# A change to a kernel

A Trainium2 kernel in raw Bass. Each change is traced through the code before it is run; then its result is given, and at the end why.

## The inputs

From the reference program:

~~~python
D_MODEL = 1024
BATCH = 1
SEQ = 512
DEPTH = 1
HEAD_DIM = 64
D_MIX = D_MODEL
D_CONV = D_MIX // 2
D_ATTN = D_MIX - D_CONV
N_HEADS = D_ATTN // HEAD_DIM
CONV_WIDTH = 3
DILATED_BRANCHES = ((128, 1), (512, 4), (2048, 16))
BLOCK = 128
D_FF = ((-(-8 * D_MODEL // 3) + 255) // 256) * 256
D_IN = 3 * D_CONV + 3 * D_ATTN
EPS = 1e-6
SSM_WIDTH = D_MODEL // 2
SSM_GROUP = 16
SSM_GROUPS = SSM_WIDTH // SSM_GROUP
SSM_STATE = 64
SSM_CHUNK_MAX = 512
DT_MIN = 1e-3
DT_MAX = 1e-1
ATTN_HEADS = 8
ATTN_WIDTH = ATTN_HEADS * HEAD_DIM
IDX_HEADS = 8
IDX_DIM = 64
IDX_SCALE = (IDX_HEADS * IDX_DIM) ** -0.5
TOPK_MAX = 256
Q_BLOCK = 128
RMS_EPS = 1e-6
IN_WIDTHS = (
    SSM_WIDTH,
    SSM_WIDTH,
    ATTN_WIDTH,
    HEAD_DIM,
    HEAD_DIM,
    ATTN_WIDTH,
    IDX_HEADS * IDX_DIM,
    IDX_DIM,
    IDX_HEADS,
    D_MODEL,
    D_MODEL,
)
IN_COLS = sum(IN_WIDTHS)
IN_SPLITS = tuple(int(s) for s in np.cumsum(IN_WIDTHS)[:-1])
_drawn_inputs = setup_inputs
def setup_inputs(seed=0):
    out = dict(first_inputs(seed))
    for name, value in second_inputs(seed + 1).items():
        if name != "x":
            out[name + "_2"] = value
    return out
def setup_inputs(seed=0):
    import zlib
    import numpy as np
    out = dict(_drawn_inputs(seed))
    spreads = {}
    factors = {'norm_g_2': 8.0,
     'b_mod_2': 8.0,
     'a_re_2': 64.0,
     'a_im_2': 64.0,
     'b_re_2': 64.0,
     'b_im_2': 64.0,
     'c_re_2': 64.0,
     'c_im_2': 64.0,
     'log_dt_2': 64.0,
     'b_glu_2': 57.596}
    for name, (base, spread) in spreads.items():
        noise = np.random.default_rng([zlib.crc32(name.encode()), seed]).standard_normal(out[name].shape)
        drawn = base * np.exp(spread * noise) if base else spread * noise
        out[name] = __import__('jax').numpy.asarray(drawn.astype(out[name].dtype))
    for name, factor in factors.items():
        out[name] = (out[name] * factor).astype(out[name].dtype)
    return out
~~~

## The kernel

This version passes the check below. Parts that the changes do not touch are left out, as marked.

~~~python
import concourse.bass as bass
from concourse import mybir
from contextlib import ExitStack
import numpy as np
F32 = mybir.dt.float32
F32R = mybir.dt.float32r
I32 = mybir.dt.int32
ALU = mybir.AluOpType
ACT = mybir.ActivationFunctionType
AX = mybir.AxisListType
P = 128
S = 512
TB = S // P
# ... lines 14 to 18 left out
HD = 64
NPAIR = 4
# ... lines 21 to 24 left out
GONE = -3e38
# ... lines 26 to 50 left out
N_AB = N_AT + 8
N_O2 = N_AB + 8
N_END = N_O2 + KD
# ... lines 54 to 59 stand in the diff
W_ARE, W_AIM, W_LDT = 0, 16, 32
NV2 = 48
C_ID, C_DG, C_BD, C_M1, C_END = 0, 128, 256, 384, 896
# ... lines 63 to 73 left out
class Steps:
    def __init__(self, eng, sem):
        self.eng, self.sem, self.base, self.k, self.i, self.per = eng, sem, 0, 0, None, 0
    def mark(self, ins):
        ins.then_inc(self.sem, 1)
        self.k += 1
        return self.k
    def need(self, k=None):
        k = self.k if k is None else k
        self.eng.wait_ge(self.sem, self.base + k if self.i is None else self.i * self.per + (self.base + k))
# ... lines 84 to 88 left out
def program(nc, io):
# ... lines 90 to 94 left out
    with ExitStack() as ctx:
        base = (nc.sbuf_base + 63) // 64 * 64
        top = [base]
        def at(name, shape, dt=F32, off=None):
            size = 4 * int(np.prod(shape[1:]))
            if off is None:
                off = top[0]
                top[0] += (size + 31) // 32 * 32
            return nc.alloc_sbuf_tensor_at(name, shape, dt, offset=off)
        def sem(name):
            return ctx.enter_context(nc.semaphore(name))
        PB = [ctx.enter_context(nc.psum_tensor(f"bank{b}", [P, S], F32)) for b in range(8)]
        SB, TBANK, OB = (PB[4], PB[5], PB[6], PB[2]), (PB[6], PB[2], PB[4], PB[5]), PB[7]
# ... lines 108 to 123 left out
        mx, nmx, rs, rinv = (at(n, [P, 8]) for n in ("mx", "nmx", "rs", "rinv"))
# ... lines 125 to 128 left out
        ident, diag, bdones = cst[:, C_ID:C_DG], cst[:, C_DG:C_BD], cst[:, C_BD:C_M1]
# ... lines 130 to 135 left out
        (qraw, kraw, vT, u_s, sqq, sqk, rq, rk, cv, yc, sqc, yo, sqa) = (
            at(n, [P, S], F32, A0 + 2048 * j) for j, n in enumerate(names))
# ... lines 138 to 159 left out
        B0 = A0 + 90112
        L = at("L", [P, 2, CB[4]], F32, B0)
        pT = at("pT", [P, 2, CB[4]], F32, B0 + 10240)
        qn, kn = at("qn", [P, S], F32, B0 + 20480), at("kn", [P, S], F32, B0 + 22528)
        vtok = at("vtok", [P, TB, P], F32, B0 + 24576)
        score, work = at("score", [P, CB[4]], F32, B0 + 26624), at("work", [P, CB[4]], F32, B0 + 31744)
        relu_b = [at(f"relu{s}", [P, S], F32, B0 + 36864 + 2048 * s) for s in range(3)]
        ybL = at("ybL", [P, KH, S], F32R, B0 + 31744)
        r1, gt, ut, sg, a32, sqx = (at(n, [P, S], F32, B0 + 26624 + 2048 * j) for j, n in
                                    enumerate(("r1", "gt", "ut", "sg", "a32", "sqx")))
        ss1 = at("ss1", [P, S], F32, B0 + 38912)
        sq2 = (sg, a32, sqx, ss1, at("sq24", [P, S], F32, B0 + 40960), gt, ut, at("sq27", [P, S], F32, B0 + 20480))
        mtr = at("mtr", [P, D], F32, B0)
# ... lines 173 to 181 stand in the diff
        et = [at(f"et{j}", [P, NCH // 2, NC // 2], F32, B0 + 8192 + 2048 * j) for j in range(4)]
        bdg = at("bdg", [P, 2, NCH, GX], F32, B0)
        cTt = at("cTt", [P, 2, NCH, GX], F32, B0 + 16384)
        braw, craw = at("braw", [P, 2, NCH, GP], F32, B0 + 20480), at("craw", [P, 2, KH, NST], F32, B0 + 22528)
        dskp = at("dskp", [P, NCH, GX], F32, B0 + 22528)
        aw, am = at("aw", [P, 2, NCH, CH], F32, B0 + 24576), at("am", [P, 2, NCH, CH], F32, B0 + 25088)
        ta, tb = at("ta", [P, NCH, CH, GX], F32, B0 + 8192), at("tb", [P, NCH, CH, GX], F32, B0 + 26624)
        kbt = at("kbt", [P, CH, P], F32, B0 + 8192)
        xaP = [at("xaP0", [P, S], F32, B0 + 18432), at("xaP1", [P, S], F32, B0 + 24576)]
        yg = [at("yg0", [P, S], F32, B0 + 18432), at("yg1", [P, S], F32, B0 + 24576)]
        thg = at("thg", [P, S], F32, B0 + 24576)
        t1, t2, t3, t4, gr, gi = (
            at(n, [P, S], F32, B0 + 2048 * j) for j, n in enumerate(("t1", "t2", "t3", "t4", "gr", "gi")))
# ... lines 195 to 198 left out
        vt2 = at("vt2", [P, TB, HD], F32, B0 + 43008)
        wtok = at("wtok", [P, TB, 8], F32, B0 + 44032)
        assert top[0] <= nc.sbuf_usable_end and A0 % 2048 == 0
        x_in = [sem(f"x_in{t}") for t in range(TB)]
        cst_in, mask_in, glu_full, vec_in, vecp_in, svec_in, s5_in, out_done = (
            sem(n) for n in ("cst_in", "mask_in", "glu_full", "vec_in", "vecp_in", "svec_in", "s5_in", "out_done"))
        w_full = [sem(f"w_full{s}") for s in range(2)]
        hi_done, lo_done = sem("hi_done"), sem("lo_done")
        slot_used = sem("slot_used")
        gfree = [sem(f"gfree{s}") for s in range(2)]
        m_full = [sem(f"m_full{s}") for s in range(2)]
        m_used = sem("m_used")
        vstep, astep, pstep = sem("vstep"), sem("astep"), sem("pstep")
        pe_pre, vec_cp, init_v, init_p = (sem(n) for n in ("pe_pre", "vec_cp", "init_v", "init_p"))
        r0d, xt_mm, xt_done, sqa_rdy, sqd_rdy, tok_ln, tok_rs, tok_nw, xna, xnd, xn_mm, h1h, h1_done, vec_rdy, s5_cv = (
# ... lines 214 to 220 stand in the diff
        ssum, ssm, rr, rc_mean, xsq_rdy, ss_used, sq_pair = (
            sem(n) for n in ("ssum", "ssm", "rr", "rc_mean", "xsq_rdy", "ss_used", "sq_pair"))
        x1_rdy, x1h, x1l = sem("x1_rdy"), sem("x1h"), sem("x1l")
        sg_rdy, a32_rdy, ah_rdy, a_done, dn_done = (sem(n) for n in ("sg_rdy", "a32_rdy", "ah_rdy", "a_done", "dn_done"))
        pw_rdy, e_out, wk_rdy, wk_mm = sem("pw_rdy"), sem("e_out"), sem("wk_rdy"), sem("wk_mm")
        cv_split = sem("cv_split")
        sq2_rdy, sq2_sum, sq2_used, h2f, h2h, h2_done = (
            sem(n) for n in ("sq2_rdy", "sq2_sum", "sq2_used", "h2f", "h2h", "h2_done"))
        trig_a, trig_r = sem("trig_a"), sem("trig_r")
        kb_cp = sem("kb_cp")
        kdup, s5_tr, rot_rdy = (sem(n) for n in ("kdup", "s5_tr", "rot_rdy"))
        d_in, w_rdy, kb_mm, kb_ev, dsk_rdy, t_rdy, wt_mm, wt_ev, xp_rdy, u_rdy, ua_rdy, ya_cp = (
            sem(n) for n in ("d_in", "w_rdy", "kb_mm", "kb_ev", "dsk_rdy", "t_rdy", "wt_mm", "wt_ev", "xp_rdy", "u_rdy", "ua_rdy",
                             "ya_cp"))
        kv_tr, kv_ev, ix_ready, relu_rdy, r_used = (sem(n) for n in ("kv_tr", "kv_ev", "ix_ready", "relu_rdy", "r_used"))
        bu_done, bu_free, h_rdy, y_mm, yg_rdy, ya_h, ya_done = (
            sem(n) for n in ("bu_done", "bu_free", "h_rdy", "y_mm", "yg_rdy", "ya_h", "ya_done"))
        e_full = [sem(f"e_full{s}") for s in range(2)]
        e_used = sem("e_used")
        th_rdy, y2h, y2_done, ybh, yb_done = (
            sem(n) for n in ("th_rdy", "y2h", "y2_done", "ybh", "yb_done"))
        mg_rdy, mgh, mg_done = sem("mg_rdy"), sem("mgh"), sem("mg_done")
        x3_rdy, xf_rdy, xf_tr, ot_done, r_fin = (sem(n) for n in ("x3_rdy", "xf_rdy", "xf_tr", "ot_done", "r_fin"))
        oh_mm, x3h, xfh, xfh_tr, oth, grh, fs_mm, f_ln, f_rs = (
            sem(n) for n in ("oh_mm", "x3h", "xfh", "xfh_tr", "oth", "grh", "fs_mm", "f_ln", "f_rs"))
        fin = [sem(f"fin{t}") for t in range(TB)]
        def wait(eng, s, v):
            if not (isinstance(v, int) and v <= 0):
                eng.wait_ge(s, v)
# ... lines 250 to 256 left out
            def next(self, k=2):
                s = Slot(0)
                s.par, s.n, s.half, s.gf = self.par, self.n + k, self.half + k // 2, self.gf + k // 2
                return s
        def settled(eng):
# ... lines 262 to 267 stand in the diff
        @block.sync
        def _(sp_):
            sp_.dma_start(cst[:], consts[:, 0:C_M1]).then_inc(cst_in, 16)
# ... lines 271 to 274 left out
            def load(s, src, width=P, shape=KD):
                wait(sp_, lo_done, s.n - 1)
# ... lines 277 to 315 left out
            def at_(i, last):
                s = Slot(N_AT + 1, 0, 2, i)
                wait(sp_, lo_done, s.n - 1)
# ... lines 319 to 338 left out
        def _(pool):
# ... lines 340 to 345 left out
                    pool.dma_start(row1[r:r + 1, e * HD:(e + 1) * HD], v).then_inc(vecp_in, 16)
            g.memset(macc[:], 0.0)
            g.memset(ssc[:], 0.0)
# ... lines 349 to 361 stand in the diff
                ins = g.tensor_copy(wkL[:, s, :], wL[s][:, (KD - 1) * P:KD * P].bitcast(F32))
            ins.then_inc(wk_rdy, 1)
            pool.wait_ge(pv, 2 * NPAIR)
# ... lines 365 to 367 left out
            mod_loads(NPAIR - 1)
            pool.wait_ge(pw_rdy, 1)
            st = Steps(pool, pstep)
            with pool.Fori(0, 2) as i:
# ... lines 372 to 374 left out
                for k in range(TL):
# ... lines 376 to 384 left out
                    last = st.mark(g.tensor_tensor(m[3], s, wc, ALU.mult))
# ... lines 386 to 451 left out
        def _(pe):
            mm = nc.tensor.matmul
            def transposes(dst, srcs, idn=ident):
                for t, src in enumerate(srcs):
                    m, kk = src.shape[1], src.shape[0]
                    ins = nc.tensor.transpose(dst[0:m, t * P:t * P + kk], src, idn[0:kk, 0:kk])
                return ins
# ... lines 459 to 466 left out
            def project(s, m=P, each=None, halves=None):
                wait(pe, gfree[s.par], s.gf)
# ... lines 469 to 479 left out
            def project_two(first, each, late, ahead, between=None):
                def blocks(s, ks):
                    sl = Slot(first, s)
                    if ks[0] == 0:
                        wait(pe, gfree[s], sl.gf)
                        pe.wait_ge(lo_done, sl.n + 1)
                    for k in ks:
# ... lines 487 to 489 left out
                        ins = mm(PB[s][:], blk(wL[s], k), hH[:, k, :], start=False, stop=(k == KD - 1),
                                 skip_group_check=True)
# ... lines 492 to 496 left out
                if between is not None:
                    between()
                blocks(1, range(ahead, KD))
            def scores(a, q, k, bs=range(TB)):
                for b in bs:
                    for hh in range(2):
                        r = slice(HD * hh, HD * hh + HD)
                        u = 2 * b + hh
                        pe.wait_ge(sc_free, a * 8 + (u + 1))
                        mm(SB[u % 4][:, 0:P * (b + 1)], q[r, blkc(b)], k[r, 0:P * (b + 1)],
                           start=True, stop=True).then_inc(sc_ready, 1)
            def split_score(o, b, q, k, kl):
# ... lines 509 to 538 stand in the diff
                    for t in ts:
                        ins = transposes(PB[k][:, t * P:(t + 1) * P], [x_n[:, t, k * P:(k + 1) * P]])
                    if done:
# ... lines 542 to 551 left out
            nc.tensor.transpose(PB[7][:, 0:NV1], row1[0:NV1, :], ident[0:NV1, 0:NV1]).then_inc(pe_pre, 1)
# ... lines 553 to 564 left out
            def head_sums(a, ks):
                freed(pe, ks)
                pe.wait_ge(sc_free, a * 8 + 4)
                settled(pe)
                lo, hi = slice(0, HD), slice(HD, P)
                for e, sq, rows in ((0, sqq, (lo, hi)), (1, sqk, (hi, lo))):
                    for r, c in zip(rows, (lo, hi)):
                        ins = mm(SB[e][c, :], ones[r, c], sq[r, :], start=True, stop=True, skip_group_check=True)
                    ins.then_inc(ss_mm, 1)
            def mix(i, last):
# ... lines 575 to 585 stand in the diff
                    for s in range(2):
                        pe.wait_ge(gfree[s], Slot(N_WO, s).gf)
                        out_half(s, 0, 0, KH - 1)
                    for s in range(2):
                        out_half(s, 0, KH - 1)
# ... lines 591 to 597 stand in the diff
                sl = Slot(N_WO, d)
                pe.wait_ge(lo_done, sl.n + 1)
                o = WB[d % 3][half]
                for k in range(k0, k1):
# ... lines 602 to 618 left out
            nc.tensor.transpose(PB[5][:, 0:NV2], row2[0:NV2, :], ident[0:NV2, 0:NV2]).then_inc(pe_pre, 1)
# ... lines 620 to 638 left out
            pe.wait_ge(o_free, NPAIR + 1)
# ... lines 640 to 715 left out
            def chunk_in(j):
                pe.wait_ge(u_rdy, j + 1)
                pe.wait_ge(ua_rdy, j + 1)
                wait(pe, bu_free, j)
# ... lines 720 to 723 left out
            def chunk_out(j):
                pe.wait_ge(h_rdy, j + 1)
                wait(pe, yg_rdy, j)
# ... lines 727 to 732 left out
            def keys_two():
                for s in range(2):
                    sl = Slot(N_KV, s)
                    wait(pe, gfree[s], sl.gf)
# ... lines 737 to 755 left out
            transposes(PB[7], [kvraw[:, blkc(b)] for b in range(TB)]).then_inc(kv_tr, 1)
            freed(pe, Slot(N_KV, 1))
            transposes(PB[2], [kiraw[0:NKI, blkc(b)] for b in range(TB)]).then_inc(kv_tr, 1)
# ... lines 759 to 765 left out
            for i in range(NPAIR):
# ... lines 767 to 770 left out
                for hh in range(2):
                    for b in range(1, TB):
                        u = 3 * hh + b - 1
                        pe.wait_ge(relu_rdy, i * 6 + (u + 1))
                        split_score(SB[u % 3], b, qx[hh], kx, kxL).then_inc(ix_ready, 1)
# ... lines 776 to 797 left out
            def att(i, last, begun=True):
                sl = Slot(N_AT + 1, 0, 2, i)
                pe.wait_ge(gfree[1], sl.gf)
                glu = [(2 * k + e, yaH[:, k, :], yaL[:, k, :], PB[1 + 2 * e][:], k == 0, k == KH - 1)
                       for e in range(2) for k in range(KH)]
                if begun:
                    products(sl, glu[:2], False)
                    scores(i + NPAIR, qn, kn, range(2, TB))
# ... lines 806 to 808 left out
                if not last:
                    project(Slot(N_AT + 1, 1, 2, i))
                else:
                    pe.wait_ge(gfree[0], Slot(N_AB).gf)
                    pe.wait_ge(y2_done, KH - 1)
# ... lines 814 to 820 stand in the diff
            att(0, False, False)
            with pe.Fori(1, NPAIR - 1) as i:
                att(i, False)
# ... lines 824 to 826 left out
            pe.wait_ge(gfree[1], Slot(N_AB, 1).gf)
# ... lines 828 to 831 left out
            with pe.Fori(1, KD // 2) as i:
                for s in range(2):
                    sl = Slot(N_AB, s, 2, i)
                    pe.wait_ge(gfree[s], sl.gf)
                    products(sl, ab_terms(s, 0, range(KH)) + ab_terms(s, 1, range(KH)))
            def to_tokens(i):
                for s in range(2):
                    pe.wait_ge(xf_rdy, i * 2 + (s + 1))
                    wait(pe, ot_done, i * 2 + 1)
                    transposes(TBANK[s], [(t3, t4)[s][:, blkc(b)] for b in range(TB)]).then_inc(xf_tr, 1)
# ... lines 842 to 848 left out
            def last_half(s, h):
                sl = Slot(N_O2, KD - 2 + s)
                if h == 0:
                    pe.wait_ge(gfree[s], sl.gf)
# ... lines 853 to 859 left out
            def half_tokens(s, h):
                pe.wait_ge(xfh, 2 * h + s + 1)
                pe.wait_ge(ot_done, KD - 1)
                wait(pe, oth, 2 * h)
                transposes(TBANK[s][:, half(h)], [(t3, t4)[s][:, blkc(b)] for b in (2 * h, 2 * h + 1)]).then_inc(xfh_tr, 1)
# ... lines 865 to 881 left out
        def _(act):
            A = nc.scalar.activation
            def copy(o, i_, scale=1.0):
                return A(o, i_, ACT.Copy, scale=scale)
            def split_hi(s):
                act.wait_ge(w_full[s.par], s.half * 16 + 16)
                wait(act, slot_used, s.n - 1)
                copy(wH[s.par][:], raw[s.par][:]).then_inc(hi_done, 1)
# ... lines 890 to 917 left out
            for j in range(2):
                act.wait_ge(x_in[2 * j + 1], 16)
                wait(act, sqa_rdy, j)
# ... lines 921 to 930 left out
            def qkv(first, i, a, between=None):
                s = [Slot(first, j, 6, i) for j in range(3)]
                wait(act, qn_rdy, a * 2)
                wait(act, ss_mm, a * 2)
                for sl, dst, sq in ((s[0], qraw, sqq), (s[1], kraw, sqk)):
                    used(sl)
                    copy(dst[:], PB[sl.par][:])
                    if sq is sqq:
                        A(sq[:], PB[sl.par][:], ACT.Square).then_inc(gfree[sl.par], 1)
                    else:
                        A(sq[HD:P, :], PB[sl.par][0:HD, :], ACT.Square)
                        A(sq[0:HD, :], PB[sl.par][HD:P, :], ACT.Square).then_inc(gfree[sl.par], 1)
                    split_hi(sl.next())
                if between is not None:
# ... lines 945 to 951 stand in the diff
                    A(r[:], SB[e][:], ACT.Ln, bias=epst[:, 0:1], scale=1.0 / HD).then_inc(ss_rd, 1)
                    act.wait_ge(ss_rd, a * 2 + (e + 1))
                    A(r[:], r[:], ACT.Exp, scale=-0.5).then_inc(rs_rdy, 1)
            def softmax(a):
                for hh in range(2):
                    act.wait_ge(nm, a * 2 + (hh + 1))
                    for b in range(TB):
                        c = 4 * hh + b
# ... lines 960 to 989 stand in the diff
                split_hi(gb.next())
                freed(act, gb)
                A(sqc[:], yc[:], ACT.Square)
                A(dyn(mixH, i), yc[:], ACT.Identity, scale=vec[:, bass.ds(i + V_GCONV, 1)]).then_inc(ych, 1)
                act.wait_ge(vtr, i + 1)
                copy(vtok[:].rearrange("p b n -> p (b n)"), PB[3][:]).then_inc(vt_done, 1)
# ... lines 996 to 1003 stand in the diff
                act.wait_ge(pv, i * 2 + 2)
                copy(yo[:], OB[:])
                A(sqa[:], OB[:], ACT.Square)
                A(dyn(mixH, i + KH), OB[:], ACT.Identity, scale=vec[:, bass.ds(i + V_GATT, 1)]).then_inc(o_free, 1)
            def dyn(t, k):
                return t[:, k, :] if isinstance(k, int) else t[:, bass.ds(k, 1), :].rearrange("p k t -> p (k t)")
            for s, n in ((t_free, 4), (ych, 1), (o_free, 1)):
                for _ in range(n):
                    act.nop().then_inc(s, 1)
# ... lines 1013 to 1046 left out
            def gate(i):
# ... lines 1048 to 1053 left out
                copy(dyn(aH, i), a32[:]).then_inc(ah_rdy, 1)
# ... lines 1055 to 1075 left out
            copy(kbt[:], PB[2][:].rearrange("p (i n) -> p i n", i=CH)).then_inc(kb_cp, 1)
            def w_evac(half):
                for b in range(4):
                    act.wait_ge(wt_mm, 4 * half + b + 1)
                    r = 8 * half + 2 * b
                    copy(s5M[:, r:r + 2].rearrange("p r e n -> p (r e n)"), PB[3 + b][:]).then_inc(wt_ev, 1)
            w_evac(0)
            xa = Slot(N_XA)
            for d in range(KD):
                act.wait_ge(h2f, d + 1)
                A(hH[:, d, :], (sg, a32)[d % 2][:], ACT.Identity, bias=mod[:, d:d + 1]).then_inc(h2h, 1)
                if d == 4:
                    act.wait_ge(w_full[0], xa.half * 16 + 16)
                    act.wait_ge(slot_used, N_DN + KF)
                    copy(wxH[:], raw[0][:]).then_inc(hi_done, 1)
            kv, ki = Slot(N_KV, 0), Slot(N_KV, 1)
            used(kv)
            copy(kvraw[:], PB[0][:]).then_inc(gfree[0], 1)
            used(ki)
            split_hi(ki.next())
            copy(kiraw[0:NKI, :], PB[1][0:NKI, :]).then_inc(gfree[1], 1)
            act.wait_ge(kb_mm, 2)
            copy(s5T[:, :, CH - 1, :], PB[7][:].rearrange("p (r x) -> p r x", x=GX)).then_inc(kb_ev, 1)
            act.wait_ge(gfree[1], Slot(N_KV, 1).gf + 1)
            copy(kx[0:HD, :], kiraw[0:HD, :])
            copy(kx[HD:P, :], kiraw[0:HD, :]).then_inc(kx_hi, 1)
            def xa_evac(j):
# ... lines 1103 to 1106 left out
                copy(xaP[j % 2][:], PB[s.par][:]).then_inc(xp_rdy, 1)
                act.wait_ge(xp_rdy, j + 1)
                act.nop().then_inc(gfree[s.par], 1)
# ... lines 1110 to 1118 left out
            copy(vt2[:], PB[7][:].rearrange("p (b n) -> p b n", b=TB)[:, :, HD:2 * HD]).then_inc(kv_ev, 1)
            act.wait_ge(kv_tr, 2)
            copy(wtok[:], PB[2][:].rearrange("p (b n) -> p b n", b=TB)[:, :, HD:HD + 8]).then_inc(kv_ev, 1)
# ... lines 1122 to 1125 left out
            for _ in range(3):
                act.nop().then_inc(relu_rdy, 1)
            def chunk_gelu(j):
# ... lines 1129 to 1131 left out
                A(yg[j % 2][:], OB[:], ACT.Gelu_apprx_tanh).then_inc(yg_rdy, 1)
            for i in range(NPAIR):
                q, z = Slot(N_IX, 0, 2, i), Slot(N_IX, 1, 2, i)
                used(q)
                wait(act, ix_ready, i * 6 + 1)
                copy(qx[0][0:HD, :], PB[0][0:HD, :])
                copy(qx[1][HD:P, :], PB[0][HD:P, :]).then_inc(qx_hi, 1)
                split_hi(q.next())
                used(z)
                for hh in range(2):
                    for b in range(1, TB):
                        u = 3 * hh + b - 1
                        act.wait_ge(ix_ready, i * 6 + (u + 2))
# ... lines 1145 to 1147 left out
                A(dyn(szb, i), PB[1][:], ACT.Silu).then_inc(gfree[1], 1)
# ... lines 1149 to 1151 left out
            for j in range(KH):
                s = Slot(N_ZA, j)
                used(s)
                A(sza[:, j, :], PB[s.par][:], ACT.Silu).then_inc(gfree[s.par], 1)
# ... lines 1156 to 1158 left out
            for j in range(KH):
                act.wait_ge(ya_cp, j + 1)
                copy(yaH[:, j, :], yaF[:, j, :]).then_inc(ya_h, 1)
            load_set(0)
            def gate(s, dst):
                used(s)
                A(dst, PB[s.par][:], ACT.Tanh, scale=0.5).then_inc(gfree[s.par], 1)
# ... lines 1166 to 1172 left out
            copy(qn[:], PB[0][:], HD ** -0.5).then_inc(gfree[0], 1)
# ... lines 1174 to 1181 left out
            def att(i, last):
                s = Slot(N_AT + 1, 0, 2, i)
                used(s)
                if not last:
                    act.wait_ge(glu_full, i * 16 + 32)
                split_hi(s.next())
                A(thg[:], PB[3][:], ACT.Tanh, bias=hbg[:, bass.ds(i, 1)], scale=0.5).then_inc(th_rdy, 1)
                if not last:
# ... lines 1190 to 1196 stand in the diff
                    split_hi(t.next())
                act.wait_ge(o_free, i + (NPAIR + 1) + 1)
                copy(dyn(ybH, i), dyn(szb, i)).then_inc(ybh, 1)
                if not last:
# ... lines 1201 to 1204 left out
            with act.Fori(0, KD // 2) as i:
# ... lines 1206 to 1209 left out
                for e in range(2):
                    act.wait_ge(mg_rdy, i * 2 + (e + 1))
                    copy(dyn(hH, i * 2 + e), dyn(tga, i * 2 + e), 0.5).then_inc(mgh, 1)
# ... lines 1213 to 1254 left out
        def _(dve):
            v = nc.vector
            TT, TS, STT = v.tensor_tensor, v.tensor_scalar, v.scalar_tensor_tensor
            MU, AD, SU = ALU.mult, ALU.add, ALU.subtract
# ... lines 1259 to 1264 left out
            def split_lo(s):
                dve.wait_ge(hi_done, s.n + 1)
                TT(wL[s.par][:], raw[s.par][:], wH[s.par][:].bitcast(F32), SU).then_inc(lo_done, 1)
# ... lines 1268 to 1277 left out
            for s, n in ((sc_free, 4), (m_used, 3), (r_used, 3), (ot_done, 1)):
                for _ in range(n):
                    dve.nop().then_inc(s, 1)
# ... lines 1281 to 1288 left out
            def token_scale(j):
# ... lines 1290 to 1295 left out
                dve.nop().then_inc(tok_nw, 1)
            def token_norm(t):
                TS(x_n[:, t, :], x_tok[:, t, :], sm[:, 4 + t:5 + t], None, MU).then_inc(xnd, 1)
# ... lines 1299 to 1314 left out
            TS(vec[:, V_GQ:V_GQ + 1], vec[:, V_GQ:V_GQ + 1], HD ** -0.5, None, MU).then_inc(vec_rdy, 1)
# ... lines 1316 to 1355 left out
            def angles():
                th, n, r, t = par(2), par(9), par(4), par(10)
                seq(lambda: TT(th, aim, par(0), MU),
# ... lines 1359 to 1363 left out
                    lambda: TS(r, th, PI, -PI, ALU.min, ALU.max),
                    lambda: TS(par(5), th, TWO_PI / 4, None, AD),
                    lambda: TS(t, par(5), PI, -TWO_PI, ALU.is_gt, MU),
                    lambda: TT(par(5), par(5), t, AD),
                    lambda: TS(par(5), par(5), PI, -PI, ALU.min, ALU.max))
                need()
                v.tensor_copy(par(3), par(5)).then_inc(trig_r, 1)
            def qk_norm(a):
                dve.wait_ge(rs_rdy, a * 2 + 1)
# ... lines 1373 to 1390 stand in the diff
                        between()
                    b, hh = u // 2, u % 2
                    dve.wait_ge(sc_ready, a * 8 + (u + 1))
                    settled(dve)
                    v.tensor_tensor_reduce(L[:, hh, CB[b]:CB[b + 1]], SB[u % 4][:, 0:P * (b + 1)], masks[b], 1.0,
# ... lines 1396 to 1402 stand in the diff
                    need()
                    for b in range(TB):
# ... lines 1405 to 1410 stand in the diff
                    wait(dve, m_used, i * 6 + m + 1)
                    o = macc[:, (m % 3) * D:(m % 3 + 1) * D]
                    STT(o, mraw[m % 2][:], col(csil, i * 2 + m // 3), o, MU, AD).then_inc(m_used, 1)
# ... lines 1414 to 1430 stand in the diff
                need()
                TS(cv[:], cuP[:, 2:S + 2], col(vec, i + (V_CONV + 8)), None, MU).then_inc(gfree[gc.par], 1)
                split_lo(gc.next())
# ... lines 1434 to 1437 left out
                used(gb)
                need()
                wait(dve, ych, i + 1)
# ... lines 1441 to 1449 stand in the diff
                mark(STT(dyn(mixL, i), yc[:], col(vec, i + V_GCONV), dyn(mixH, i).bitcast(F32), MU, SU))
# ... lines 1451 to 1459 stand in the diff
                    dve.nop().then_inc(rc_mean, 1)
                    dve.wait_ge(rr, 1)
                    need(newton(rc[:], nt1[:], nt2[:]))
                else:
                    split_lo(Slot(3, 3, 6, i).next())
                    mod_rows(i, range(2, 4))
                    split_lo(Slot(3, 4, 6, i).next())
                    mod_rows(i, range(4, 6))
                    split_lo(Slot(3, 5, 6, i).next())
                dve.wait_ge(o_free, i + 2)
                mark(TT(ssa[:], ssa[:], sqa[:], AD))
                mark(STT(dyn(mixL, i + KH), yo[:], col(vec, i + V_GATT), dyn(mixH, i + KH).bitcast(F32), MU, SU))
                if last:
                    need()
                    dve.nop().then_inc(ssum, 1)
# ... lines 1475 to 1503 left out
            for d in range(KD):
# ... lines 1505 to 1509 left out
                TT(wo2[d % 2][:], oa[:], ra[:], MU).then_inc(gfree[sl.par], 1)
# ... lines 1511 to 1528 left out
            def gate(i):
                g_, u_ = Slot(N_FF, 0, 2, i), Slot(N_FF, 1, 2, i)
                used(g_)
                TT(gt[:], PB[0][:], r1[:], MU).then_inc(gfree[0], 1)
# ... lines 1533 to 1535 left out
                TT(ut[:], PB[1][:], r1[:], MU).then_inc(gfree[1], 1)
# ... lines 1537 to 1541 left out
                TT(dyn(aL, i), a32[:], dyn(aH, i).bitcast(F32), SU).then_inc(a_done, 1)
# ... lines 1543 to 1622 left out
            def c_blocks():
# ... lines 1624 to 1631 left out
                dve.nop().then_inc(s5_cv, 1)
# ... lines 1633 to 1672 left out
            chores = {
# ... lines 1674 to 1676 left out
                9: lambda: (dve.wait_ge(slot_used, N_DN + 8), joined(s5W, 0, SU)),
# ... lines 1678 to 1691 left out
            dve.nop().then_inc(w_rdy, 1)
# ... lines 1693 to 1701 left out
            dve.nop().then_inc(sq2_sum, 1)
# ... lines 1703 to 1712 left out
            for d in range(KD):
                wait(dve, h2_done, d - 1)
# ... lines 1715 to 1719 left out
            TT(wxL[:], raw[0][:], wxH[:].bitcast(F32), SU).then_inc(lo_done, 1)
# ... lines 1721 to 1726 left out
            v.tensor_copy(kn[HD:P, :], kvraw[0:HD, :]).then_inc(kdup, 1)
            dve.wait_ge(kx_hi, 1)
            TT(kxL[0:HD, :], kiraw[0:HD, :], kx[0:HD, :].bitcast(F32), SU)
            TT(kxL[HD:P, :], kiraw[0:HD, :], kx[0:HD, :].bitcast(F32), SU).then_inc(kdup, 1)
# ... lines 1731 to 1822 left out
            masks = [score[:, CB[b]:CB[b + 1]] for b in range(TB)]
# ... lines 1824 to 1967 left out
~~~

## The check

Each version is built for the chip and then run in the instruction-level simulator with its race detector on. The run must end, and the outputs must be finite and agree with the reference within bounds. A version can fail by a data race, a semaphore race, a deadlock, NaN or inf, wrong values, a read of memory that it has not written, or a refusal by the build. The simulator fills memory that was never written with NaN and refuses most reads of bytes that still belong to an earlier tile.

## Change 1, to the kernel above

~~~diff
--- before.py
+++ after.py
@@ -54,6 +54,7 @@
 SQ_ADDED = 4
 CB = [0, 128, 384, 768, 1280]
 OFF = [0, 512, 896, 1152, 1280]
+NB = 10
 V_GMIX, V_CONV, V_GCONV, V_GATT, V_GFFN, V_C, V_NG, V_BMOD, V_BGLU, V_DSK, V_FG, V_GQ, V_GK = \
     0, 8, 20, 24, 28, 36, 44, 52, 76, 84, 88, 96, 97
 NV1 = 98
@@ -173,9 +174,8 @@
         wxH, wxL = at("wxH", [P, 1024], F32R, A0 + 32768), at("wxL", [P, 1024], F32R, A0 + 36864)
         wkH, wkL = at("wkH", [P, 2, P], F32R, A0 + 28704), at("wkL", [P, 2, P], F32R, A0 + 29728)
         mred, mfold = at("mred", [P, 96], F32, B0 + 4096), at("mfold", [32, 3, 96], F32, B0 + 4608)
-        q1 = [at(f"q1{e}", [P, S], F32R, B0 + 26624 + 2048 * e) for e in range(2)]
-        k1 = [at(f"k1{e}", [P, S], F32R, B0 + 30720 + 2048 * e) for e in range(2)]
-        k1L = [at(f"k1L{e}", [P, S], F32R, B0 + 34816 + 2048 * e) for e in range(2)]
+        turned = at("turned", [P, TB, 2 * NB, 32], F32, B0 + 26624)
+        pTd = at("pTd", [P, TB, 2 * NB, 32], F32, B0 + 10240)
         qx = [at("qx0", [P, S], F32R, B0 + 20480), at("qx1", [P, S], F32R, B0 + 12288)]
         kx, kxL = at("kx", [P, S], F32R, B0 + 14336), at("kxL", [P, S], F32R, B0 + 16384)
         eb = at("eb", [P, 2, NCH // 2, NC], F32, B0)
@@ -214,7 +214,8 @@
             sem(n) for n in ("r0d", "xt_mm", "xt_done", "sqa_rdy", "sqd_rdy", "tok_ln", "tok_rs", "tok_nw", "xna", "xnd",
                              "xn_mm", "h1h", "h1_done", "vec_rdy", "s5_cv"))
         ss_mm, ss_rd, rs_rdy, qn_rdy = (sem(n) for n in ("ss_mm", "ss_rd", "rs_rdy", "qn_rdy"))
-        q_hi, q_lo, qx_hi, kx_hi = (sem(n) for n in ("q_hi", "q_lo", "qx_hi", "kx_hi"))
+        qx_hi, kx_hi, turn_rdy, turn_in, turn_used = (
+            sem(n) for n in ("qx_hi", "kx_hi", "turn_rdy", "turn_in", "turn_used"))
         vtr, vt_done, ych = sem("vtr"), sem("vt_done"), sem("ych")
         sc_ready, sc_free, nm, ex, pn = (sem(n) for n in ("sc_ready", "sc_free", "nm", "ex", "pn"))
         tr_mm, t_free, pv, o_free, yo_rdy = (sem(n) for n in ("tr_mm", "t_free", "pv", "o_free", "yo_rdy"))
@@ -262,6 +263,10 @@
             eng.nop(nofuse=True)
         def freed(eng, s):
             eng.wait_ge(gfree[s.par], s.gf + 1)
+        def places(hh, qb):
+            return slice(1 + qb, 1 + qb + 5 * qb + 1, 5) if hh == 0 else slice(5 * qb, 6 * qb + 1)
+        def place_of(hh, kb):
+            return slice(5 * kb + 1 + kb, 5 * kb + 1 + TB) if hh == 0 else slice(6 * kb, 5 * (TB - 1) + kb + 1, 5)
         def blk(t, k):
             return t[:, k * P:(k + 1) * P]
         block = ctx.enter_context(nc.Block())
@@ -349,13 +354,22 @@
             g.memset(ssa[:], 0.0).then_inc(init_p, 1)
             pool.wait_ge(xnd, TB - 1)
             pool.dma_start(mask1[:], consts[:, C_M1:C_END]).then_inc(mask_in, 16)
-            def mod_loads(i):
+            def turned_moves(a):
+                pool.wait_ge(turn_rdy, 2 * TB * (a + 1))
+                pool.wait_ge(turn_used, a + 1)
+                settled(pool)
+                for q in range(TB):
+                    pool.dma_start(pTd[:, q].rearrange("p b c -> p (b c)"),
+                                   turned[32 * q:32 * q + 32].rearrange("p j b c -> p j (b c)")).then_inc(turn_in, 16)
+            def mod_loads(i, between=None):
                 for m in range(6):
+                    if m == 2 and between is not None:
+                        between()
                     pool.wait_ge(m_used, i * 6 + (m + 2))
                     pool.dma_start(mraw[m % 2][:], w_mod_2[0][bass.ds(i * (2 * P) + (m // 3) * P, P),
                                                              (m % 3) * D:(m % 3 + 1) * D]).then_inc(m_full[m % 2], 16)
             with pool.Fori(0, NPAIR - 1) as i:
-                mod_loads(i)
+                mod_loads(i, lambda: turned_moves(i))
             pool.wait_ge(lo_done, N_WO + 2)
             for s in range(2):
                 g.tensor_copy(wkH[:, s, :], wH[s][:, (KD - 1) * P:KD * P].bitcast(F32))
@@ -509,30 +523,37 @@
                 n = P * (b + 1)
                 mm(o[:, 0:n], q[:, blkc(b)], k[:, 0:n], start=True, stop=False)
                 return mm(o[:, 0:n], q[:, blkc(b)], kl[:, 0:n], start=False, stop=True)
-            def split_scores(a):
-                for hh in range(2):
-                    for b in range(TB):
-                        pe.wait_ge(sc_free, a * 8 + (4 * hh + b + 1))
-                        split_score(SB[b], b, q1[hh], k1[hh], k1L[hh]).then_inc(sc_ready, 1)
             def blkc(b):
                 return slice(b * P, (b + 1) * P)
-            def attend(a, v, vcol):
+            def attend_turned(a, v, vcol):
+                pe.wait_ge(turn_in, 16 * TB * (a + 1))
+                wait(pe, o_free, a + 1)
+                for kb in range(TB):
+                    for hh in range(2):
+                        r = slice(HD * hh, HD * hh + HD)
+                        ins = mm(OB[r, P * kb:S], v[:, kb, vcol(hh)],
+                                 pTd[:, :, place_of(hh, kb), :].rearrange("p i b c -> p b i c"),
+                                 start=(kb == 0), stop=(kb == TB - 1), skip_group_check=True)
+                        if kb == TB - 1:
+                            ins.then_inc(pv, 1)
+                pe.nop().then_inc(turn_used, 1)
+            def attend(a, n, v, vcol):
                 for hh in range(2):
                     pe.wait_ge(pn, a * 2 + (hh + 1))
                     for kb in range(TB):
-                        pe.wait_ge(t_free, a * 8 + (4 * hh + kb + 1))
+                        pe.wait_ge(t_free, n * 8 + (4 * hh + kb + 1))
                         transposes(TBANK[kb], [L[:, hh, CB[b] + P * kb:CB[b] + P * kb + P] for b in range(kb, TB)]
                                    ).then_inc(tr_mm, 1)
                 wait(pe, o_free, a + 1)
                 for kb in range(TB):
-                    pe.wait_ge(t_free, a * 8 + (kb + 9))
+                    pe.wait_ge(t_free, n * 8 + (kb + 9))
                     for hh in range(2):
                         r = slice(HD * hh, HD * hh + HD)
                         ins = mm(OB[r, P * kb:S], v[:, kb, vcol(hh)], pT[:, hh, OFF[kb]:OFF[kb + 1]],
                                  start=(kb == 0), stop=(kb == TB - 1), skip_group_check=True)
                         if kb == TB - 1:
                             ins.then_inc(pv, 1)
-            for s in (ix_ready, xf_tr):
+            for s in (ix_ready, xf_tr, turn_used):
                 pe.nop().then_inc(s, 1)
             def x_blocks(ts, ks, done=False):
                 for k in ks:
@@ -575,11 +596,18 @@
                 for j in range(3):
                     project(Slot(3, j, 6, i))
                 freed(pe, Slot(2, 0, 6, i))
-                transposes(PB[3], [vT[:, blkc(b)] for b in range(TB)]).then_inc(vtr, 1)
+                if last:
+                    for b in range(TB):
+                        for j in range(TB):
+                            ins = mm(PB[3][32 * j:32 * j + 32, blkc(b)], vT[:, P * b + j:P * b + P:TB], ident,
+                                     start=True, stop=True, skip_group_check=True)
+                    ins.then_inc(vtr, 1)
+                else:
+                    transposes(PB[3], [vT[:, blkc(b)] for b in range(TB)]).then_inc(vtr, 1)
                 pe.wait_ge(ss_rd, i * 2 + 2)
                 pe.wait_ge(xt_done, KD)
-                pe.wait_ge(q_lo, i + 1)
-                split_scores(i)
+                pe.wait_ge(qn_rdy, i * 2 + 2)
+                scores(i, qn, kn)
                 if not last:
                     qkv(6, i)
                 if last:
@@ -591,7 +619,10 @@
                 pe.wait_ge(vt_done, i + 1)
                 if last:
                     mm(PB[3][:], ones[:], ssc[:], start=True, stop=True).then_inc(ssm, 1)
-                attend(i, vtok, lambda hh: slice(HD * hh, HD * hh + HD))
+                if last:
+                    attend(i, 0, vtok, lambda hh: slice(HD * hh, HD * hh + HD))
+                else:
+                    attend_turned(i, vtok, lambda hh: slice(HD * hh, HD * hh + HD))
                 if not last:
                     head_sums(i + 1, Slot(7, 0, 6, i))
             def out_half(d, half, k0=0, k1=KH):
@@ -814,7 +845,7 @@
                     products(Slot(N_AB), ab_terms(0, 0, range(KH - 1)))
                     pe.wait_ge(th_rdy, KH)
                     products(Slot(N_AB), ab_terms(0, 1, range(KH - 1)))
-                attend(i + NPAIR, vt2, lambda hh: slice(0, HD))
+                attend(i + NPAIR, i + 1, vt2, lambda hh: slice(0, HD))
                 if not last:
                     freed(pe, Slot(N_AT + 1, 1, 2, i))
                     scores(i + (NPAIR + 1), qn, kn, range(2))
@@ -945,7 +976,8 @@
                     between()
                 used(s[2])
                 wait(act, vtr, a)
-                copy(vT[:], PB[s[2].par][:]).then_inc(gfree[s[2].par], 1)
+                copy(vT[:].rearrange("n (b p j) -> n b p j", b=TB, j=TB),
+                     PB[s[2].par][:].rearrange("n (b j p) -> n b p j", b=TB, j=TB)).then_inc(gfree[s[2].par], 1)
             def head_rsqrt(a):
                 for e, r in enumerate((rq, rk)):
                     act.wait_ge(ss_mm, a * 2 + (e + 1))
@@ -960,30 +992,20 @@
                         l = L[:, hh, CB[b]:CB[b + 1]]
                         ins = A(l, l, ACT.Exp, bias=nmx[:, c:c + 1], accum_out=rs[:, c:c + 1])
                     ins.then_inc(ex, 1)
-            def p_evac(a):
+            def p_evac(t):
                 for hh in range(2):
                     for kb in range(TB):
-                        act.wait_ge(tr_mm, a * 8 + (4 * hh + kb + 1))
+                        act.wait_ge(tr_mm, t * 8 + (4 * hh + kb + 1))
                         n = S - P * kb
                         copy(pT[:, hh, OFF[kb]:OFF[kb + 1]], TBANK[kb][:, 0:n]).then_inc(t_free, 1)
             def mix(i, last):
                 head_rsqrt(i)
                 u, gc, gb = (Slot(3, j, 6, i) for j in range(3))
-                def key_high(e):
-                    r = slice(HD * e, HD * e + HD)
-                    copy(k1[e][0:HD, :], kn[r, :])
-                    copy(k1[e][HD:P, :], kn[r, :]).then_inc(q_hi, 1)
-                act.wait_ge(qn_rdy, i * 2 + 1)
-                copy(q1[0][0:HD, :], qn[0:HD, :])
-                copy(q1[1][HD:P, :], qn[HD:P, :])
-                act.wait_ge(qn_rdy, i * 2 + 2)
-                key_high(0)
                 used(u)
                 if not (isinstance(i, int) and i == 0):
                     wait(act, ych, i + 1)
                 copy(u_s[:], PB[u.par][:]).then_inc(gfree[u.par], 1)
                 split_hi(u.next())
-                key_high(1)
                 used(gc)
                 split_hi(gc.next())
                 used(gb)
@@ -996,8 +1018,8 @@
                 softmax(i)
                 if not last:
                     qkv(6, i, i + 1)
-                p_evac(i)
                 if last:
+                    p_evac(0)
                     rsqrt(rc[:], PB[3][:], 1.0 / HALF, 1, rr)
                 if not last:
                     split_hi(Slot(6, 2, 6, i).next())
@@ -1190,7 +1212,7 @@
                     t = Slot(N_AT + 1, 1, 2, i)
                     used(t)
                     copy(qn[:], PB[0][:], HD ** -0.5).then_inc(gfree[0], 1)
-                p_evac(i + NPAIR)
+                p_evac(i + 1)
                 freed(act, s)
                 copy(dyn(y2H, i), dyn(sza, i), 0.5).then_inc(y2h, 1)
                 if not last:
@@ -1373,18 +1395,6 @@
                 STT(qn[:], qraw[:], vec[:, V_GQ:V_GQ + 1], rq[:], MU, MU).then_inc(qn_rdy, 1)
                 dve.wait_ge(rs_rdy, a * 2 + 2)
                 STT(kn[:], kraw[:], vec[:, V_GK:V_GK + 1], rk[:], MU, MU).then_inc(qn_rdy, 1)
-            def score_max(a, masks, between=None):
-                for hh in range(2):
-                    if hh and between is not None:
-                        between()
-                    for b in range(TB):
-                        u, c = 4 * hh + b, 4 * hh + b
-                        dve.wait_ge(sc_ready, a * 8 + (u + 1))
-                        settled(dve)
-                        v.tensor_tensor_reduce(L[:, hh, CB[b]:CB[b + 1]], SB[b][:, 0:P * (b + 1)], masks[b], 1.0,
-                                               GONE, AD, ALU.max, mx[:, c:c + 1]).then_inc(sc_free, 1)
-                    dve.wait_ge(sc_free, a * 8 + (4 * hh + 4 + 4))
-                    TS(nmx[:, 4 * hh:4 * hh + 4], mx[:, 4 * hh:4 * hh + 4], -1.0, None, MU).then_inc(nm, 1)
             def head_max(a, masks, between=None):
                 for u in range(2 * TB):
                     if u == TB and between is not None:
@@ -1396,7 +1406,11 @@
                                            GONE, AD, ALU.max, mx[:, 4 * hh + b:4 * hh + b + 1]).then_inc(sc_free, 1)
                 dve.wait_ge(sc_free, a * 8 + (2 * TB + 4))
                 TS(nmx[:], mx[:], -1.0, None, MU).then_inc(nm, 2)
-            def normalise(a):
+            def turn(hh, qb):
+                v.transpose(turned[:, :, places(hh, qb), :].rearrange("p j b c -> p b j c"),
+                            L[:, hh, CB[qb]:CB[qb + 1]].rearrange("p (b j c) -> p b j c", j=TB, c=32)
+                            ).then_inc(turn_rdy, 1)
+            def normalise(a, turning=False):
                 for hh in range(2):
                     dve.wait_ge(ex, a * 2 + (hh + 1))
                     mark(v.reciprocal(rinv[:, 4 * hh:4 * hh + 4], rs[:, 4 * hh:4 * hh + 4]))
@@ -1405,6 +1419,11 @@
                         l = L[:, hh, CB[b]:CB[b + 1]]
                         ins = TS(l, l, rinv[:, 4 * hh + b:4 * hh + b + 1], None, MU)
                     ins.then_inc(pn, 1)
+                    if turning:
+                        dve.wait_ge(pn, a * 2 + (hh + 1))
+                        dve.wait_ge(turn_used, a + 1)
+                        for b in range(TB):
+                            turn(hh, b)
             def mod_rows(i, ms):
                 for m in ms:
                     dve.wait_ge(m_full[m % 2], i * 48 + 16 * (m // 2 + 1))
@@ -1414,17 +1433,7 @@
             def mix(i, last):
                 qk_norm(i)
                 u, gc, gb = (Slot(3, j, 6, i) for j in range(3))
-                def key_low(e):
-                    r = slice(HD * e, HD * e + HD)
-                    TT(k1L[e][0:HD, :], kn[r, :], k1[e][r, :].bitcast(F32), SU)
-                    return TT(k1L[e][HD:P, :], kn[r, :], k1[e][r, :].bitcast(F32), SU)
-                dve.wait_ge(q_hi, i * 2 + 1)
-                TT(q1[0][HD:P, :], qn[0:HD, :], q1[0][0:HD, :].bitcast(F32), SU)
-                TT(q1[1][0:HD, :], qn[HD:P, :], q1[1][HD:P, :].bitcast(F32), SU)
-                key_low(0)
                 split_lo(u.next())
-                dve.wait_ge(q_hi, i * 2 + 2)
-                key_low(1).then_inc(q_lo, 1)
                 used(gc)
                 freed(dve, u)
                 mark(TT(cuP[:, 2:S + 2], PB[gc.par][:], u_s[:], MU))
@@ -1441,9 +1450,9 @@
                 TT(yc[:], PB[gb.par][:], cv[:], MU).then_inc(gfree[gb.par], 1)
                 masks1 = [mask1[:, S - P * (b + 1):S] for b in range(TB)]
                 if last:
-                    score_max(i, masks1, lambda: split_lo(gb.next()))
+                    head_max(i, masks1, lambda: split_lo(gb.next()))
                 else:
-                    score_max(i, masks1)
+                    head_max(i, masks1)
                     split_lo(gb.next())
                 dve.wait_ge(ych, i + 2)
                 mark(TT(ssc[:], ssc[:], sqc[:], AD))
@@ -1451,9 +1460,9 @@
                 if last:
                     need()
                     dve.nop().then_inc(cv_split, 1)
+                normalise(i, not last)
                 if not last:
                     mod_rows(i, range(0, 2))
-                normalise(i)
                 if last:
                     dve.wait_ge(astep, 1)
                     need(mean(PB[3][:], 1.0 / HALF, nt1[:]))
~~~

### Trace

1. Hunks in order.
 - `NB = 10`.
 - `q1`, `k1`, `k1L` go; `turned` (B0+26624) and `pTd` (B0+10240) appear.
 - `q_hi`, `q_lo` go; `turn_rdy`, `turn_in`, `turn_used` appear.
 - `places` and `place_of` are added.
 - Pool: `turned_moves` runs before load m=2 for pairs 0 to 2.
 - PE: `split_scores` goes, `attend_turned` comes, `attend` takes `n`, and `turn_used` gets an initial nop.
 - PE mix: strided matmuls into PB[3] for the last pair; `scores(i, qn, kn)` after `qn_rdy`.
 - PE second attention: `attend(i + NPAIR, i + 1, ...)`.
 - ACT: permuted `vT` copy, `p_evac(t)`, key and query copies removed.
 - DVE: `score_max` becomes `head_max`, `turn` is added, `key_low` is removed, and `normalise` moves before `mod_rows`.

2. Bytes. `turned` holds 4·20·32·4 = 10240 B, so B0+26624 to B0+36864. The removed operands spanned 26624 to 38912, so the range is a subset. `pTd` covers 10240 to 20480, exactly the extent of `pT`. `L` ends at 10240 and `qn` begins at 20480. No overlap with either.

3. Do the places collide? For hh=0, place = 1+qb+5kb: qb=0 gives 1; qb=1 gives 2,7; qb=2 gives 3,8,13; qb=3 gives 4,9,14,19. For hh=1, place = 5qb+kb: 0; 5,6; 10,11,12; 15 to 18. All twenty differ and fill 0 to 19. `place_of(0,0)` is 1..4 and `place_of(0,3)` is 19. `place_of(1,0)` is 0,5,10,15 and `place_of(1,3)` is 18. Each lists qb from kb to 3, so every read block has been written.

4. Key order. The vector transpose works in 32×32 blocks, as the Trainium skill's VectorE page says. Hence `turned[32q+c, j, place, r]` = L at query 32q+r, key 128kb+32j+c. The DMA takes 32 partitions × 4 j in order onto 128 partitions: partition 4c+j. Both sides count 128·640 = 32·4·640 elements, and SBUF partitions come from dim 0 on each side. `vT` column 128b+4p+j receives PB column 128b+32j+p, so its transpose puts key 32j+p at partition 4p+j. They agree. The moving operand, rearranged to b, i, c, yields query 32i+c, N = 512, 384, 256, 128 for kb=0..3, matching `OB[r, P*kb:S]`.

5. The last pair uses ordinary `pT`, so does `vtok` need natural order? `vT[:, P*b+j:P*b+P:TB]` has 32 columns, 4p+j, and lands at partitions 32j+p, which is key 32j+p. With identity as the moving operand the result is the transpose. Each matmul is a one-shot group with disjoint output, so clearing bits in the quadrant harms nothing. Column starts 0, 32, 64, 96 are legal with M=32. Natural order is restored.

6. Normalised L before `turn`: each head's final TS increments `pn`, then DVE waits `pn >= 2a+hh+1`. For a=0 that is 1, then 2; for a=2 it is 5, then 6. No other incrementer is printed. The read follows the completed writes.

7. `turn_rdy`: eight increments per pair, and Pool waits for 8, 16, 24. `turn_in`: four DMAs of 16, and PE waits for 64, 128, 192, always the whole total. The next pair's DMAs need the next `turn_rdy`, and that pair's turns first wait for `turn_used` 2 or 3, signalled after the preceding PE wait. No partial count can satisfy a PE wait.

8. `pe.nop().then_inc(turn_used, 1)` follows matmuls reading `pTd`. The Trainium skill's PSUM page warns that a trailing nop does not report completion. Can the next DMA overwrite `pTd` early? Pool also needs turns of pair a+1. DVE reaches those only after `dve.wait_ge(o_free, i + 2)`; ACT adds that `o_free` after `pv >= 2i+2`; `pv` sits on the final two matmuls. PE matmuls complete in order, so all readers are finished. Reuse of `turned` needs only that `turn_in` arrived, which the PE wait before the nop gives. Both reuses are ordered.

9. Switch to `pT`: ACT `p_evac(0)` waits `tr_mm >= 1`, from PE transposes after `attend_turned(2)`. The pTd readers and the DMA writes behind them precede it.

10. Can Pool and DVE deadlock? Pair 0: loads m=0,1 need `m_used` 2 and 3, supplied by three initial nops. Pool then blocks for eight turns. DVE runs `normalise` before any `mod_rows(0, ...)`, so the turns need no load. Load m=2 needs 4, from row 0. Pair 1: load m=0 needs 8, m=1 needs 9, both supplied by pair 0's six rows. DVE's last split for PE's `qkv(6, i)` follows `mod_rows(0,1)`, whose loads preceded the block. The last pair calls no `between`. No cycle.

11. Scores: `scores` uses u=2b+hh and SB[u%4]; `head_max` decodes `u // 2, u % 2` and the same bank. Eight `sc_ready` and eight `sc_free` per pair remain. `nm` rises by 2 after `sc_free` reaches 8a+12, so `softmax` finds both heads. PE waits both `qn_rdy`; DVE overwrites `qn` only after consuming all eight scores. Removed `q_lo` protected only removed tiles.

12. Transpose counts: last mix has n=0; first `t_free` waits 1 to 4 meet the initial nops, later ones reach 12. Second attention starts at n=1: waits 9 to 12 are met by 4+8. ACT waits `tr_mm` 9 onwards. TBANK in the last mix: the `pn` wait implies SB scores were consumed. Left-out lines show no further users, so nothing is claimed about them.

13. Legality: pTd slice has partition plus three free dims, F32; transpose input and output share shape [128, qb+1, 4, 32]. The DMA's differently grouped shapes and the matmul's 2-D output against a grouped moving operand rest on the builder's acceptance; equal element counts are what the printed lines show.

14. Weighing: layout, counts, reuse and progress all close. The riskiest new access is the DMA write of `pTd` after a nop signal, closed by `dve.wait_ge(o_free, i + 2)` with `pv` behind it. The remaining doubt is operand shape acceptance by the build. The forecast is a pass.

Verdict before the run: it passes the check (chance of passing: 79 in 100).

### Result

The version passed the check.

## Why change 1 passed

A near version deadlocked:

~~~text
DeadlockException: Deadlock detected!
simulate(): machine quiescent with 30 timeline(s) still parked — deadlock:
  core 0 I-1669: parked on SemWait { wait: SyncWait { sync_type: semaphore, id: 162, ant_name: Some("t_free"), wait_mode: sem_ge_imm, wait_value: Some(6), wait_reg: None }, receive_overhead_ns: 29 }
  core 0 I-4199: parked on SemWait { wait: SyncWait { sync_type: semaphore, id: 161, ant_name: Some("tr_mm"), wait_mode: sem_ge_imm, wait_value: Some(4098), wait_reg: None }, receive_overhead_ns: 8 }
[cut]
~~~

From that version to this one:

~~~diff
--- before.py
+++ after.py
@@ -993,8 +993,8 @@
                         ins = A(l, l, ACT.Exp, bias=nmx[:, c:c + 1], accum_out=rs[:, c:c + 1])
                     ins.then_inc(ex, 1)
-            def p_evac(n):
+            def p_evac(t):
                 for hh in range(2):
                     for kb in range(TB):
-                        act.wait_ge(tr_mm, n * 8 + (4 * hh + kb + 1))
+                        act.wait_ge(tr_mm, t * 8 + (4 * hh + kb + 1))
                         n = S - P * kb
                         copy(pT[:, hh, OFF[kb]:OFF[kb + 1]], TBANK[kb][:, 0:n]).then_inc(t_free, 1)
~~~

The fragile place is the count pairing between PE's `attend` and ACT's `p_evac`, because the new path stops the first pairs from using `tr_mm` and `t_free`. The rule comes from the code: each wait must name a total that the other engine reaches.

Here `act.wait_ge(tr_mm, t * 8 + (4 * hh + kb + 1))` keeps its index `t` apart from the width `n = S - P * kb`. With t=0 the waits are 1 to 8. With t=i+1 the first wait is 9, matching PE's `t_free` formula with the same index.

In the near version the index was also called `n`. The first trip waits for 1, then sets n=512. The next asks for 512·8+(0+1+1)=4098, the value printed for `tr_mm`. Only one evacuation was then issued, so `t_free` stands at 4 initial nops plus 1, or 5. PE passes 1 to 5 and parks at hh=1, kb=1, where 0·8+4+1+1=6, the value printed for `t_free`. PE needs ACT's next evacuation, and ACT waits for a `tr_mm` total that PE never reaches.

By the same arithmetic a chip would stall too (not run).

The trace in hindsight. Step 12 decided it: it recounts the `t_free` waits (1 to 4 on nops, later ones up to 12, then 9 to 12 met by 4+8) and `tr_mm` from 9. It takes the per-trip index as stable without noting that the width `n` is set inside the same loop; in this version `t` makes that true. Steps 7, 8 and 10 close the other handshakes with correct totals: 64, 128, 192 for `turn_in`, and `m_used` 8 and 9 against 3+6.

Step 13 rested on a guess about the builder's shape acceptance, which the pass settles. Step 12 also left unseen users of the counters open; the pass settles that for the simulator.

To carry over. When a helper's argument sets a semaphore wait inside a loop, check that no line in that loop rebinds the same Python name, then compute the wait for the second trip as well as the first.
